# A change to a kernel

A Trainium2 kernel in raw Bass. Each change is traced through the code before it is run; then its result is given, and at the end why.

## The inputs

From the reference program:

~~~python
D_MODEL = 2048
BATCH = 1
SEQ = 256
DEPTH = 1
CHUNK = 64
Q_BLOCK = 128
HEAD_DIM = 128
N_HEADS = 4
BRANCH_W = N_HEADS * HEAD_DIM
N_BRANCH = 3
LEFT_CHUNKS = 8
BAND = (LEFT_CHUNKS + 1) * CHUNK
MAX_REL = 128
N_REL = 2 * MAX_REL + 1
QKVG_COLS = N_BRANCH * 4 * BRANCH_W
IN_COLS = QKVG_COLS + N_HEADS + N_BRANCH * D_MODEL
EPS = 1e-6
NEG = -1e30
CTX_LEN = 256
GRID_W = 64
N_DIR = 2
MIX_WIDTH = D_MODEL
GLA_HEADS = 4
GLA_WIDTH = MIX_WIDTH // 2
GLA_DV = GLA_WIDTH // GLA_HEADS
GLA_DK = GLA_DV // 2
GLA_LR = 16
GLA_NORMALIZER = 16.0
MLSTM_HEADS = 4
MLSTM_WIDTH = MIX_WIDTH - GLA_WIDTH
MLSTM_DV = MLSTM_WIDTH // MLSTM_HEADS
MLSTM_DK = MLSTM_DV // 2
D_FF = 128 * ((8 * D_MODEL // 3 + 127) // 128)
CONV_K = 3
PROJ_SIZES = (GLA_HEADS * GLA_DK, GLA_HEADS * GLA_DK, GLA_WIDTH, GLA_WIDTH, GLA_LR,
              MLSTM_HEADS * MLSTM_DK, MLSTM_HEADS * MLSTM_DK, MLSTM_WIDTH, MLSTM_WIDTH,
              N_DIR * 2 * MLSTM_HEADS)
PROJ_WIDTH = sum(PROJ_SIZES)
def setup_inputs(seed=0):
    out = dict(first_inputs(seed))
    for name, value in second_inputs(seed + 1).items():
        if name != "x":
            out[name + "_2"] = value
    return out
def setup_inputs(seed=0):
    import zlib
    import numpy as np
    out = dict(_drawn_inputs(seed))
    spreads = {}
    factors = {'norm_g': 5.242,
     'b_f': 51.096,
     'b_gate': 8.0,
     'qk_norm_g': 8.0,
     'b_mod_2': 18.256,
     'gla_g_norm_2': 26.152,
     'mlstm_g_norm_2': 200.0,
     'conv_b_2': 64.0,
     'ctx_2': 4.028,
     'c_ctx_2': 3.323,
     'g_norm1_2': 6.475,
     'g_norm2_2': 8.0,
     'gla_w_lr_2': 3.074,
     'gla_b_lr_2': 8.0}
    for name, (base, spread) in spreads.items():
        noise = np.random.default_rng([zlib.crc32(name.encode()), seed]).standard_normal(out[name].shape)
        drawn = base * np.exp(spread * noise) if base else spread * noise
        out[name] = __import__('jax').numpy.asarray(drawn.astype(out[name].dtype))
    for name, factor in factors.items():
        out[name] = (out[name] * factor).astype(out[name].dtype)
    return out
~~~

## The kernel

This version passes the check below. Parts that the changes do not touch are left out, as marked.

~~~python
import concourse.bass as bass
from concourse import mybir
import numpy as np
F32 = mybir.dt.float32
F32R = mybir.dt.float32r
I32 = mybir.dt.int32
ROOT_BITS = 0x5F3759DF
ALU = mybir.AluOpType
ACT = mybir.ActivationFunctionType
AX_X = mybir.AxisListType.X
P = 128
T = 256
RT = T // P
# ... lines 14 to 19 stand in the diff
HD = 128
HEADS = 4
BW = HEADS * HD
NBR = 3
MAX_REL = 128
CHUNK = 64
EPS = 1e-6
NEG = -1e30
SCALE = float(HD) ** -0.5
FF = 5504
FCH = FF // P
GDV = 256
NORMALIZER = 16.0
DC = D // NBLK
# ... lines 34 to 43 left out
U_FFN = U_OUT2 + DC * BU
# ... lines 45 to 49 left out
def constants():
    t = np.arange(P)
    row, col = t[:, None], t[None, :]
# ... lines 53 to 84 left out
GROUPS = ((0, 4), (4, 7))
GROUP_COLS = tuple(P * (hi - lo) for lo, hi in GROUPS)
def level_constants():
    t = np.arange(P)
    row, col = t[:, None], t[None, :]
    sums, pairs = [], []
    for d in range(2):
        for lo, hi in GROUPS:
            for key in range(2):
                for size in LEVEL_SIZES[lo:hi]:
                    half = size // 2
# ... lines 96 to 101 left out
                    cols = t[(t % size >= half) == (d == key)]
# ... lines 103 to 110 left out
HALF = P // 2
# ... lines 112 to 120 left out
MOD_BLOCKS = 8
# ... lines 122 to 125 left out
SUM_W = 2 * NBLK
FFN_SUMS = (6, 7)
# ... lines 128 to 140 left out
def pair_places():
    rows, row_loads, sums, sum_loads = {}, {}, {}, {}
    first = KC * (MOD_BLOCKS - 1)
# ... lines 144 to 153 left out
def sum_places():
    first = {2: (8 * B_OUT + 13, 20), 3: (8 * B_CTX + 4, 20), 4: (8 * B_CTX + 27, 20), 5: (8 * B_X + 2, 18)}
# ... lines 156 to 183 left out
Y_AHEAD = HEADS
# ... lines 185 to 200 left out
def build(nc, a):
# ... lines 202 to 231 left out
    sg = at("sg", [P, RT, NBLK], F32, 193.5)
# ... lines 233 to 249 left out
    stat = at("stat", [P, 64], F32, 206.625)
# ... lines 251 to 260 left out
    xres = at("xres", [P, RT, D], F32, 161.5)
# ... lines 262 to 300 left out
    gtb = at("gtb", [P, D], F32, 129.5)
    tmp_dn = at("tmp_dn", [P, RT, NBLK], F32, 191.5)
# ... lines 303 to 311 left out
    x2_sb = at("x2_sb", [P, RT, D], F32, 48)
    squares = at("squares", [P, RT, NBLK], F32, 195.5)
    gt2b = at("gt2b", [P, D], F32, 81)
# ... lines 315 to 318 left out
    gemm_ps = nc.alloc_psum_tensor("gemm_ps", [P, 2, RT, NBLK], F32)
    ps = nc.alloc_psum_tensor("ps", [P, 4, NBLK], F32)
# ... lines 321 to 327 left out
    mod_d = nc.dram_tensor("mod_d", [4, 2, MODC], F32, kind="Internal").ap()
# ... lines 329 to 333 left out
    def S(name):
        if name not in sems:
            sems[name] = nc.alloc_semaphore(name)
        return sems[name]
# ... lines 338 to 349 left out
    hi_done, lo_done, used = S("hi_done"), S("lo_done"), S("used")
    evac_act, evac_dve = S("evac_act"), S("evac_dve")
# ... lines 352 to 363 left out
        if use in ("x", "ctx"):
# ... lines 365 to 370 left out
    with nc.Block() as block:
        @block.sync
        def _(sp):
# ... lines 374 to 377 left out
            def row_unit(i):
# ... lines 379 to 381 left out
                row, col = UK * j, n * NBLK
                sp.dma_start(mraw[:, j % SLOTS], w_mod[:, row:row + UK, col:col + NBLK]).then_inc(mod_in[j % SLOTS], 16)
            def sum_unit(n, j):
# ... lines 385 to 390 left out
                src = w_mod[:, j, bass.ds(MOD_BLOCKS * NBLK + n * SUM_W, SUM_W)]
                dst = mraw_ffn[:, j % SLOTS] if n in FFN_SUMS else mraw[:, j % SLOTS].rearrange("p k c -> p (k c)")
                sp.dma_start(dst, src).then_inc(mod_in[j % SLOTS], 16)
            def units(w, q, col, first=0, count=BU, row=0, mod=None):
# ... lines 395 to 424 left out
            sp.dma_start(wf[:, :, 0:HEADS], w_in[:, :, QKVG_COLS:GATE0]).then_inc(S("wf_in"), 16)
            sp.wait_ge(S("rel_ext"), 1)
            sp.dma_start(ext_d, rel_ext).then_inc(S("rel_out"), 16)
# ... lines 428 to 430 left out
            sp.wait_ge(S("rel_out"), 16)
            sp.dma_start(ext_rows_d, ext_d.rearrange("h m -> (h m)").partition_broadcast(P)).then_inc(S("rel_out"), 16)
            for b in range(2, 12):
                units(w_in, 2 * b, b * NBLK, mod=fetches(b))
                if b == 2:
                    sp.wait_ge(S("rel_out"), 32)
                    diagonals = bass.AP(tensor=ext_rows_d.tensor, offset=P - 1, ap=[[HEADS * 384 - 1, P], [384, HEADS], [1, T]])
                    sp.dma_start(relb[:], diagonals).then_inc(S("rel_in"), 16)
            bg = a["b_gate"]
            for g in range(DC):
                if g >= 2:
                    sp.wait_ge(biased, g - 1)
                sp.dma_start(gate_bias[g % 2][:, :], bg[0, g * NBLK:(g + 1) * NBLK].partition_broadcast(P)).then_inc(gbias_in, 16)
# ... lines 444 to 448 left out
            for c in range(DC):
                for j in range(2):
                    sp.wait_ge(biased, DC + 2 * c + j - 1)
                    sp.dma_start(gate_bias[j][:, :], bg[0, (j + 1) * D + c * NBLK:(j + 1) * D + (c + 1) * NBLK].partition_broadcast(P)).then_inc(gbias_in, 16)
# ... lines 453 to 473 left out
            def ffn_units(q, f, n, mod=None):
                for i in range(BU):
                    slot = i % SLOTS
                    sp.wait_ge(lo_done, 4 * q + i + 1 - SLOTS)
                    dst = raw[:, slot, :, 0:2 * n].rearrange("p k (s c) -> p k s c", s=2)
                    for s in range(2):
                        sp.dma_start(dst[:, :, s], w_up2[:, UK * i:UK * i + UK, s, bass.ds(f, n)]).then_inc(raw_in[slot], 16)
                    if mod:
                        mod(i)
            def ffn_sum_unit(b, i):
                at = 2 * (b + 1 - FFN_FIRST) + (i - 3) // 2
                if i in (3, 5) and 0 <= at < 2 * KC:
                    sum_unit(FFN_SUMS[at // KC], at % KC)
            for b in range(FB - 1):
                ffn_units(U_FFN // SLOTS + 2 * b, T * b, T, lambda i: ffn_sum_unit(b, i))
            ffn_units(U_FFN // SLOTS + 2 * (FB - 1), T * (FB - 1), P)
            with sp.Fori(0, DC // 2) as i:
                for k in range(2):
                    for u in range(DU):
                        s = DU * k + u
# ... lines 494 to 507 stand in the diff
            def folding(dst, src, add=True):
                fold_steps[0] += 16
                if add:
                    pool.dma_start(dst, src, accum_op=ALU.add, max_dma_last_dim=4 * SUM_W).then_inc(mod_out, 16)
                else:
                    pool.dma_start(dst, src).then_inc(mod_out, 16)
                pool.wait_ge(mod_out, fold_steps[0])
            def halves(rows, last):
                while rows > last:
                    rows //= 2
                    folding(fold_d[0:rows], fold_d[rows:2 * rows])
            def group_leaves(kind, n):
                pool.wait_ge(sum_used, OPS_AHEAD(kind, n) + (ROW_OPS if kind == "rows" else KC))
# ... lines 521 to 526 left out
            def sum_folds(n):
                halves(P, 2)
                cols = mod_d[0, 0:1, MOD_BLOCKS * NBLK + n * SUM_W:MOD_BLOCKS * NBLK + (n + 1) * SUM_W]
# ... lines 530 to 534 left out
            def gate_bias(part):
                cols = slice(part * D, (part + 1) * D)
                pool.dma_start(mod_d[0, 0:1, cols], a["b_mod_2"][:, cols], accum_op=ALU.add).then_inc(S("row_bias"), 16)
# ... lines 538 to 545 left out
            pool.wait_ge(evac_dve, 12)
            pool.dma_start(xres[:], xv).then_inc(S("xres_in"), 16)
            for r in range(2):
                for v in range(2):
                    for g in range(4):
                        at_row = 64 * v + 16 * g
                        pool.dma_start(mvr[at_row:at_row + 16, r], mod_d[g, r, v * D:(v + 1) * D].rearrange("(j p) -> j p", p=P)).then_inc(S("mvr_in"), 16)
            pool.dma_start(mvb[:, :], a["b_mod_2"][0, 0:2 * D].rearrange("(j p) -> j p", p=P)).then_inc(S("mvr_in"), 16)
# ... lines 554 to 566 left out
            pool.wait_ge(evac_dve, 16)
            pool.dma_start(x1_d, xres[:]).then_inc(S("x1_out"), 16)
# ... lines 569 to 602 left out
            for n in range(4):
                pool.wait_ge(used, U_DOWN + 5 + 4 * n)
                rt, cols = n // 2, slice(n % 2 * D // 2, (n % 2 + 1) * D // 2)
# ... lines 606 to 608 left out
        def _(act):
# ... lines 610 to 620 left out
            def splits(q, lo, hi, ffn=False):
                for i in range(lo, hi):
                    split(q + i // SLOTS, i % SLOTS, ffn)
# ... lines 624 to 627 left out
            def scaled_rows(dst, src, c):
                for rt in range(RT):
                    cols = slice(c * NBLK, (c + 1) * NBLK)
# ... lines 631 to 687 left out
            def head_squares(seg, t, rt):
                act.wait_ge(evac_act, 4 * seg + t + 1)
                for h in range(HEADS):
                    col = head_col(t, rt, h)
                    lo = t * BW + h * HD
                    ins = act.activation(squared[:, :], br[seg % 2][:, rt, lo:lo + HD], ACT.Square,
                                         accum_out=head_stat[:, 0, col:col + 1])
# ... lines 695 to 698 left out
            def evict(seg, b):
                B = 4 * seg + b
                if seg == 3:
                    act.wait_ge(biased, b + 1)
                    act.activation(xn[:, :, b * NBLK:(b + 1) * NBLK], gemm_ps[:, B % 2], ACT.Sigmoid).then_inc(evac_act, 1)
# ... lines 704 to 711 left out
            for seg in range(4):
                for b in range(4):
                    B = 4 * seg + b
# ... lines 715 to 739 left out
            with act.Fori(0, DC) as c:
                q = U_PAIRS // SLOTS + 2 * PAIR // SLOTS * c
                for j in range(2):
                    splits(q, PAIR * j + 2, PAIR * j + BU + 3)
                    act.wait_ge(biased, DC + 2 * c + j + 1)
                    act.wait_ge(evac_dve, DC + 2 * c + j)
                    act.activation(sg[:], gemm_ps[:, 0] if j else ps[:, 0:2], ACT.Sigmoid).then_inc(evac_act, 1)
                    splits(q, PAIR * j + BU + 3, PAIR * j + PAIR + 2)
            def sums(src, rt):
                act.activation(xn[:, rt], src[:, rt], ACT.Square, accum_out=stat[:, 32 + rt:33 + rt])
                if rt == RT - 1:
                    act.activation(stat[:, 40:41], gbias[:, 0:1], ACT.Copy).then_inc(S("n_ss"), 1)
            sq_done = [0]
            def square_of(c, rt, src, junk):
                at_col = 48 + DC * rt + c
                sq_done[0] += 1
                act.activation(junk(rt), src[:, rt, c * NBLK:(c + 1) * NBLK], ACT.Square,
                               accum_out=stat[:, at_col:at_col + 1]).then_inc(S("sq_done"), 1)
                act.wait_ge(S("sq_done"), sq_done[0])
            def squares_of(c, src, junk):
# ... lines 760 to 770 stand in the diff
                        turned("merged", i - 2)
                    splits(U_OUT // SLOTS + 2 * c, i, 11 if c == DC - 1 and i == 9 else i + 1)
                    if c == 1 and i in (5, 8):
                        act.wait_ge(S("ctx_in"), 16 if i == 5 else 32)
                        act.wait_ge(evac_dve, 12)
# ... lines 776 to 781 left out
            for cb in range(6):
                for i in range(2, 10):
                    if cb or i > 2:
                        splits(U_CTX // SLOTS + 2 * cb, i, 11 if cb == 5 and i == 9 else i + 1)
                    if cb == 5:
                        turned("x1", i - 2)
                    if cb == 1 and i in (3, 6):
                        act.wait_ge(evac_dve, 16)
# ... lines 790 to 794 left out
                dst = cm if cb < 3 else cg
                act.activation(dst[:, :, cb % 3 * NBLK:(cb % 3 + 1) * NBLK], gemm_ps[:, (B_CTX + cb) % 2], ACT.Copy).then_inc(evac_act, 1)
            pre = sx[:, 0:2].rearrange("p a b -> p (a b)").rearrange("p (t d g h) -> p t d g h", t=4, d=2, g=2)
            sp8 = sx[:, 2].rearrange("p (t d h) -> p t d h", t=4, d=2)
            def step(s):
# ... lines 800 to 823 left out
                if s in (25, 26, 29, 30):
                    half = (s - 25) % 4
                    act.activation(spd[half][:], spd[half][:], ACT.Ln, bias=1.0).then_inc(S("g_sp"), 1)
# ... lines 827 to 870 left out
            def head_squares(g, summed):
                for rt in range(RT):
                    me(act.activation(hsq[:, rt], y[:, rt, g * GDV:(g + 1) * GDV], ACT.Square,
                                      accum_out=sx[:, 8, 8 * rt + g:8 * rt + g + 1]))
# ... lines 875 to 884 left out
            def gla_consume(k):
                h, v = k // 6, k % 6
                if v == 0 and h < HEADS:
                    bank = take()
# ... lines 889 to 891 left out
                    act.activation(gqT[:, h % 2, 1], bank[:, T:2 * T], ACT.Copy).then_inc(S("g_free"), 1)
                if v == 0 and h:
                    bank = take()
                    if h >= 2:
                        act.wait_ge(S("g_o"), 2 * (h - 1))
                    act.activation(sc[:, 2:4].rearrange("p r t -> p (r t)"), bank[:, 0:T], ACT.Copy).then_inc(S("g_free"), 1)
                if v in LEVEL_FILLS:
                    rt, g = LEVEL_FILLS[v]
                    lo, hi = GROUPS[g]
                    last_use = 5 * h + (1 + g if rt else g * 2 - 2)
                    for d in range(2):
                        bank = take()
                        if d == 0 and last_use > 0:
                            act.wait_ge(S("g_mult"), last_use)
                        src = bank[:, 0:GROUP_COLS[g]].rearrange("p (c l s) -> p c l s", c=2, s=HALF)
                        act.activation(lexp[:, :, lo:hi, 1 - d, :], src, ACT.Exp).then_inc(S("g_free"), 1)
# ... lines 908 to 911 left out
                if v == 4:
                    for rt in range(RT):
                        bank = take()
# ... lines 915 to 918 left out
            for xb in range(12):
# ... lines 920 to 926 left out
                at_col = ((xb + 2) % 4 if xb >= 8 else xb % 4) * NBLK
                dst = (xm, xg, gates)[xb // 4][:, :, at_col:at_col + NBLK]
# ... lines 929 to 931 left out
                act.activation(dst, gemm_ps[:, (B_X + xb) % 2],
                               ACT.Copy if xb < 8 else ACT.Sigmoid if xb < 10 else ACT.Silu).then_inc(evac_act, 1)
            for c in range(DC):
                for i in range(2, 8 if c == DC - 1 else 10):
                    if c == 0 and i - 2 >= Y_AHEAD:
                        turned("y", i - 2)
                    splits(U_OUT2 // SLOTS + 2 * c, i, i + 1)
                    if c == 0:
                        step(96 + i)
                    if c and i == 5:
                        act.wait_ge(evac_dve, 16 + c)
                        squares_of(c - 1, xres, lambda rt: y[:, rt, (c - 1) * NBLK:c * NBLK])
            def scaled_tile(rt, c):
                cols = slice(c * NBLK, (c + 1) * NBLK)
# ... lines 946 to 957 stand in the diff
                    act.activation(sil[:, 0:finish], acc[:, 0:finish], ACT.Silu).then_inc(S("f_sil"), 1)
                if i == 5 and finish:
                    act.wait_ge(S("f_fv"), b - 1)
                    act.activation(ft_hi[:, bass.ds((b - 2) * 2, finish)], fv[:, 0:finish], ACT.Copy).then_inc(S("f_hi"), 1)
                if i == 5 and start:
                    act.wait_ge(used, U_FFN + BU * b)
                    conv, gate = channel_banks(1 - par)
                    for f in range(start):
                        act.activation(gp[:, f, 1:5, 1:65], conv[:, f, 0:T].rearrange("p (y x) -> p y x", y=4), ACT.Copy)
                    act.activation(up_sb[:, 0:start], gate[:, 0:start, 0:T], ACT.Copy).then_inc(evac_act, 1)
                if i == 7 and start:
                    act.wait_ge(S("f_sums"), b)
                    for f in range(start):
                        fc = (b - 1) * 2 + f
                        ins = act.activation(acc[:, f].rearrange("p (y x) -> p y x", y=4), gp[:, f, 0:4, 0:64], ACT.Identity,
# ... lines 973 to 991 left out
            for i in range(2, 18):
                splits(U_DOWN // SLOTS, i, i + 1)
# ... lines 994 to 996 left out
            splits(U_DOWN // SLOTS, 18, DU + 4)
            for c in range(DC):
                if 0 < c < DC - 1:
                    splits(U_DOWN // SLOTS, DU * c + 4, DU * (c + 1) + 4)
                if c < DC - 1:
                    act.wait_ge(evac_dve, 21 + c)
# ... lines 1003 to 1013 stand in the diff
            def split(q, slot):
                dve.wait_ge(hi_done, 4 * q + slot + 1)
                n = columns(q)
                dve.tensor_tensor(w_lo[:, slot, :, 0:n], raw[:, slot, :, 0:n], w_hi[:, slot, :, 0:n].bitcast(F32),
                                  ALU.subtract).then_inc(lo_done, 1)
            def splits(q, lo, hi):
                for i in range(lo, hi):
                    split(q + i // SLOTS, i % SLOTS)
            def inverse_root(ss, r, mean_of, t, u):
                me(dve.tensor_scalar(t, ss, 1.0 / mean_of, EPS, ALU.mult, ALU.add))
                me(dve.tensor_scalar(r.bitcast(I32), t.bitcast(I32), -0.5, float(ROOT_BITS), ALU.mult, ALU.add))
# ... lines 1025 to 1031 left out
            def turned(use, g, scale=None, bias=None):
# ... lines 1033 to 1036 left out
                bank = ps[:, g % 2]
                value = turned_value(use, g)
                if scale is None:
                    dve.tensor_copy(value.rearrange("p a b -> p (a b)"), bank).then_inc(S("tr_val"), 1)
                else:
                    for k in range(UK):
                        kc = UK * g + k
                        b = bias[:, kc:kc + 1] if bias is not None else None
                        ins = dve.tensor_scalar(value[:, k], bank[:, k * T:(k + 1) * T], scale[:, kc:kc + 1], b,
                                                ALU.mult, ALU.add if bias is not None else ALU.bypass)
                    ins.then_inc(S("tr_val"), 1)
            def turned_rest(use, g):
                dve.wait_ge(S("tr_hi"), BU * tr_use[use] + g + 1)
                dve.tensor_tensor(a_lo[:, UK * g:UK * g + UK], turned_value(use, g),
                                  a_hi[:, UK * g:UK * g + UK].bitcast(F32), ALU.subtract).then_inc(S("tr_lo"), 1)
# ... lines 1052 to 1076 stand in the diff
            def q_and_k(hh):
                h = hh % HEADS
                return br[hh // HEADS % 2][:, :, 0:2 * BW].rearrange("p r (t c) -> p r t c", t=2)[:, :, :, h * HD:(h + 1) * HD]
            def head_roots(seg):
# ... lines 1081 to 1090 left out
            def head(hh, i):
# ... lines 1092 to 1099 left out
                if i == 6 and r < 2:
                    dve.wait_ge(S("h_L"), hh + 1)
                    for rt in range(RT):
                        part = pC[:, rt * T:rt * T + P * (rt + 1)]
# ... lines 1104 to 1110 left out
                    dve.tensor_scalar(stat[:, 16:18], stat[:, 18:20], -1.0, None, ALU.mult).then_inc(S("h_mx"), 1)
# ... lines 1112 to 1136 left out
            def block_rows(j):
                n, k = j // KC, j % KC
                place, tile, ahead = k // UK % SLOTS, tile_of("rows", n), OPS_AHEAD("rows", n)
# ... lines 1140 to 1155 left out
            def sum_row(n, j):
                place, tile, ahead = j % SLOTS, tile_of("sum", n), OPS_AHEAD("sum", n)
# ... lines 1158 to 1162 left out
                by = cs_kept[:, j:j + 1]
# ... lines 1164 to 1235 left out
            for seg in range(4):
                for b in range(4):
                    B = 4 * seg + b
# ... lines 1239 to 1378 left out
            def step(s):
# ... lines 1380 to 1465 left out
                if 34 <= s < 62:
# ... lines 1467 to 1503 left out
                    if i == 8:
# ... lines 1505 to 1511 left out
                        for d in range(2):
                            for rt in range(RT):
                                dst = y[:, rt, D // 2 + h * GDV:D // 2 + (h + 1) * GDV]
                                src = (pD, pA)[d][:, rt * GDV:(rt + 1) * GDV]
# ... lines 1516 to 1554 left out
            def gated(g):
                cols = slice(g * GDV, (g + 1) * GDV)
# ... lines 1557 to 1565 left out
            def gla_mult(k):
# ... lines 1567 to 1570 left out
                kk = lambda rt: gqT[:, h % 2, 1, rt * P:(rt + 1) * P]
# ... lines 1572 to 1627 left out
            for c in range(DC):
                for i in range(2, 8 if c == DC - 1 else 10):
                    if c == 0:
                        if i - 2 >= Y_AHEAD:
                            turned_rest("y", i - 2)
                        if Y_AHEAD <= i - 1 < BU:
                            turned("y", i - 1, vec[:, 0:16])
                    splits(U_OUT2 // SLOTS + 2 * c, i, i + 1)
                    if c == 0:
                        step(96 + i)
                    if c == 1 and i == 7:
                        dve.wait_ge(S("mv_ps"), 2)
                        mod_vectors(pC[:, 0:32], 124, vec[:, 32:48], pC[:, P:P + 32], parts=1)
                        dve.engine_nop().then_inc(S("mv_done"), 1)
                    if c == 2 and i == 6:
                        dve.wait_ge(S("cw_ps"), 1)
                        dve.tensor_copy(cw[:, :], pC[:, 0:10 * FCH]).then_inc(S("gp_zero"), 1)
                if c == 0:
# ... lines 1646 to 1660 stand in the diff
                cols = slice(c * NBLK, (c + 1) * NBLK)
                for rt in range(RT):
                    ins = dve.tensor_tensor(sg[:, rt], gemm_ps[:, c % 2, rt], gtb[:, cols], ALU.mult)
                me(ins)
                dve.tensor_tensor(xres[:, :, cols], xres[:, :, cols], sg[:], ALU.add).then_inc(evac_dve, 1)
            def ffn_hook(b, i, par, start, finish):
# ... lines 1667 to 1673 left out
                if i == 6 and start:
                    dve.wait_ge(evac_act, 42 + b)
                    conv, gate = channel_banks(1 - par)
# ... lines 1677 to 1679 left out
                    dve.tensor_tensor(up_sb[:, 0:start], up_sb[:, 0:start], gate[:, 0:start, T:2 * T], ALU.add).then_inc(S("f_sums"), 1)
# ... lines 1681 to 1694 left out
            def ffn_block(b, par, start=2, finish=2):
                for i in range(2, 10):
                    first = isinstance(b, int) and b == 0
# ... lines 1698 to 1703 left out
                    splits(U_FFN // SLOTS + 2 * b, i, i + 1)
                    ffn_hook(b, i, par, start, finish)
                    at = 2 * (b - FFN_FIRST) + (i - 3) // 2
                    if i in (3, 5) and 0 <= at < 2 * KC:
                        sum_row(FFN_SUMS[at // KC], at % KC)
# ... lines 1709 to 1714 left out
            for i in range(2, 18):
                splits(U_DOWN // SLOTS, i, i + 1)
                ffn_hook(22, i, 0, 0, 2)
                ffn_hook(22, i - 2, 0, 1, 0)
                ffn_hook(23, i - 10, 1, 0, 1)
            for c in range(DC):
# ... lines 1721 to 1727 stand in the diff
                if c == 0:
                    dve.wait_ge(S("gt2_in"), 16)
                    dve.wait_ge(S("x2_in"), 80)
                if c == DC - 1:
                    break
                dve.wait_ge(used, U_DOWN + DU * (c + 1))
                cols = slice(c * NBLK, (c + 1) * NBLK)
                for rt in range(RT):
# ... lines 1736 to 1758 stand in the diff
                        turning=None, turned=None,
                        turning_next=None, by_tile=0, ahead=0, next_turns=BU, out=None):
                if turning:
                    turned = turning[0]
                    for g in range(ahead, 2):
# ... lines 1764 to 1775 stand in the diff
                        pe.wait_ge(S("tr_lo"), BU * tr_use[turned] + i + 1)
                    kks = [kk for kk in range(UK) if UK * i + kk < chunks]
                    if i == units - by_tile:
                        for j in range(i, units):
                            pe.wait_ge(lo_done, u0 + j + 1)
                            for kk in range(UK):
# ... lines 1782 to 1791 stand in the diff
                    if turning_next and i < next_turns:
                        turn(*turning_next, i)
                    if after:
                        after(i)
            ROWS = ("ctx", "x1", "x2")
            def turn(use, src, first, g):
# ... lines 1798 to 1804 left out
                if use == "merged" and UK * g * P >= (DC - 1) * NBLK:
                    pe.wait_ge(evac_dve, 12)
                if use in ROWS:
                    pe.wait_ge(S("rows_set"), DC * ROWS.index(use) + UK * g * P // NBLK + 1)
                for k in range(UK):
                    for rt in range(RT):
# ... lines 1811 to 1813 left out
                        part = src[:, rt, from_col:from_col + P]
# ... lines 1815 to 1836 left out
            def rows(hh):
                r, h = hh // HEADS, hh % HEADS
                src = br[r % 2]
# ... lines 1840 to 1912 left out
            for seg in range(4):
                for b in range(4):
                    B = 4 * seg + b
# ... lines 1916 to 1928 left out
            for c in range(DC):
                B = B_UP0 + c
# ... lines 1931 to 2098 left out
            def gla_fill(k):
# ... lines 2100 to 2103 left out
                if v == 0 and h < HEADS:
# ... lines 2105 to 2107 left out
                    bank = give()
# ... lines 2109 to 2112 left out
                if v == 0 and 0 < h <= HEADS:
                    bank = give()
# ... lines 2115 to 2119 left out
                if v in LEVEL_FILLS:
# ... lines 2121 to 2123 left out
                    at_col = sum(GROUP_COLS[:g])
                    for d in range(2):
                        sums(give()[:, 0:GROUP_COLS[g]], rt, d, lsum[:, d, at_col:at_col + GROUP_COLS[g]]).then_inc(S("g_ps"), 1)
                if v == 4:
                    bank = give()
                    sums(bank[:, 0:2 * P], 0, 0, edge_sums[:, 0:2 * P])
                    sums(bank[:, 2 * P:3 * P], 0, 1, edge_sums[:, 3 * P:]).then_inc(S("g_ps"), 1)
                    bank = give()
                    sums(bank[:, 0:P], 1, 0, edge_sums[:, P:2 * P])
                    sums(bank[:, P:3 * P], 1, 1, edge_sums[:, 2 * P:]).then_inc(S("g_ps"), 1)
# ... lines 2134 to 2191 left out
            for c in range(DC):
                if c < 2:
                    pe.wait_ge(evac_act, 41 + c)
                else:
                    pe.wait_ge(evac_dve, 16 + c - 1)
                def after(u):
                    second_vectors(BU * c + u)
                product(U_OUT2 + BU * c, 0, c % 2, a_hi, a_lo, BU, after=after,
                        turning=("y", y, KC // 2) if c == 0 else None, ahead=Y_AHEAD, by_tile=SLOTS if c == DC - 1 else 0)
            def ffn_block(b, par, nf=2):
                if isinstance(b, int) and b == 0:
                    pe.wait_ge(evac_dve, 20)
                    for g in range(2):
                        turn("x2", y, 0, g)
                elif isinstance(b, int) and b == 1:
                    pe.wait_ge(S("tr_val"), TR("x2"))
# ... lines 2208 to 2210 left out
                for i in range(BU):
                    if isinstance(b, int) and b == 0:
                        pe.wait_ge(S("tr_lo"), BU * tr_use["x2"] + i + 1)
                    pe.wait_ge(lo_done, U_FFN + BU * b + i + 1)
                    tiles = [(banks[:, f], (side * nf + f) * P) for side, banks in enumerate(channel_banks(par)) for f in range(nf)]
                    for kk in range(UK):
                        k = UK * i + kk
                        for bank, c0 in tiles:
                            pe.matmul(bank.rearrange("p (a t) -> p a t", a=2), w_hi[:, i % SLOTS, kk, c0:c0 + P],
# ... lines 2220 to 2236 left out
            for c in range(DC):
                if c < 2:
                    pe.wait_ge(S("f_sums"), 21)
                else:
                    pe.wait_ge(evac_dve, 20 + c - 1)
                def after(u):
                    if c == 0 and u == 19:
                        pe.wait_ge(S("f_lo"), FB)
                product(U_DOWN + DU * c, (DU * c) % SLOTS, c % 2, ft_hi, ft_lo, DU, chunks=FCH, after=after,
                        by_tile=SLOTS if c == DC - 1 else 0)
_INS = [
    "x", "norm_g", "w_in", "b_f", "b_gate", "qk_norm_g", "rel_bias", "w_up", "w_out", "c_2", "ctx_2", "c_ctx_2",
    "w_mod_2", "b_mod_2", "g_norm1_2", "g_norm2_2", "w_in_2", "gla_w_lr_2", "gla_b_lr_2", "mlstm_b_gate_2",
    "gla_g_norm_2", "mlstm_g_norm_2", "w_out_2", "w_up_2", "conv_w_2", "conv_b_2", "w_down_2", "g_final_2",
]
_OUTS = [((1, T, D), "float32")]
def kernel(**inputs):
# ... lines 2254 to 2272 left out
~~~

## The check

Each version is built for the chip and then run in the instruction-level simulator with its race detector on. The run must end, and the outputs must be finite and agree with the reference within bounds. A version can fail by a data race, a semaphore race, a deadlock, NaN or inf, wrong values, a read of memory that it has not written, or a refusal by the build. The simulator fills memory that was never written with NaN and refuses most reads of bytes that still belong to an earlier tile. The race detector takes semaphore waits and drains, with what follows from them, as order. Queue order serves between TensorE's matmuls and transposes, except in the row-tile case below; on another engine it does not order a compute instruction's write after an earlier compute instruction's read, whatever the distance. It also counts as data races, when nothing orders them, two engines on one PSUM bank and 32-partition quadrant, reads included; two matmuls from different row tiles of one tiling mode into one bank and quadrant; and two Pool instructions in which different Q7 cores both read or both write the same 16 partitions, the cores being counted from each operand's start partition. A wait on an engine's compute instruction covers its earlier compute instructions. Most reads of SBUF or PSUM bytes last written under another tensor's name are refused, padding included.

## Change 1, to the kernel above

~~~diff
--- before.py
+++ after.py
@@ -14,6 +14,7 @@
 D = 2048
 KC = D // P
 NBLK = 512
+HALF_N = NBLK // 2
 UK = 2
 SLOTS = 4
 BU = KC // UK
@@ -494,14 +495,23 @@
                         q = U_DOWN // SLOTS + 2 * DU // SLOTS * i + s // SLOTS
                         rows = w_dn[:, UK * u:min(UK * u + UK, FCH), bass.ds((2 * i + k) * NBLK, NBLK)]
                         unit(q, s % SLOTS, rows)
-            for n in range(4):
-                rt, cols = n // 2, slice(n % 2 * D // 2, (n % 2 + 1) * D // 2)
-                if n % 2 == 0:
-                    sp.wait_ge(S("out_left"), rt + 1)
-                else:
-                    sp.wait_ge(S("out_right"), 2 * (rt + 1))
+            def out_store(rt, lo, hi):
+                cols = slice(lo * NBLK, hi * NBLK)
                 sp.dma_start(out_v[:, rt, cols], x2_sb[:, rt, cols]).then_inc(S("out_in"), 16)
-            sp.wait_ge(S("out_in"), 64)
+            sp.wait_ge(S("out_left"), 2)
+            out_store(0, 0, 2)
+            sp.wait_ge(S("out_left"), 3)
+            sp.wait_ge(S("out_right"), 1)
+            out_store(0, 2, 4)
+            sp.wait_ge(S("out_right"), 2)
+            out_store(1, 2, 3)
+            sp.wait_ge(S("out_left"), 4)
+            out_store(1, 0, 1)
+            sp.wait_ge(S("out_right"), 3)
+            out_store(1, 3, 4)
+            sp.wait_ge(S("out_left"), 5)
+            out_store(1, 1, 2)
+            sp.wait_ge(S("out_in"), 96)
         @block.gpsimd
         def _(pool):
             fold_steps = [0]
@@ -760,11 +770,19 @@
                 for rt in range(RT):
                     square_of(c, rt, src, junk)
             def last_square(rt, src, junk, nth):
-                if rt == 0:
-                    act.wait_ge(S("tile_in"), nth)
+                act.wait_ge(S("tile_in"), 2 * nth - 1)
+                square_of(DC - 1, rt, src, junk)
+            def half_square(half, src, junk, nth):
+                if half == 0:
+                    act.wait_ge(S("tile_in"), 2 * nth)
                 else:
                     act.wait_ge(evac_dve, 20 if nth == 1 else 20 + DC)
-                square_of(DC - 1, rt, src, junk)
+                lo = (DC - 1) * NBLK + HALF_N * half
+                at_col = (55, 58)[half]
+                sq_done[0] += 1
+                act.activation(junk(1)[:, HALF_N * half:HALF_N * (half + 1)], src[:, 1, lo:lo + HALF_N], ACT.Square,
+                               accum_out=stat[:, at_col:at_col + 1]).then_inc(S("sq_done"), 1)
+                act.wait_ge(S("sq_done"), sq_done[0])
             for c in range(DC):
                 for i in range(2, 10):
                     if c == 0:
@@ -946,12 +964,18 @@
                 ins = act.activation(y[:, rt, cols], xres[:, rt, cols], ACT.Identity, scale=stat[:, 34 + rt:35 + rt])
                 if rt == RT - 1:
                     ins.then_inc(S("rows_set"), 1)
-            for rt in range(RT):
-                last_square(rt, xres, lambda rt: y[:, rt, (DC - 1) * NBLK:DC * NBLK], 1)
-                splits(U_FFN // SLOTS, rt, rt + 1, ffn=True)
-                act.wait_ge(S("root_out"), rt + 1)
-                for c in range(2):
-                    scaled_tile(rt, c)
+            junk = lambda rt: y[:, rt, (DC - 1) * NBLK:DC * NBLK]
+            last_square(0, xres, junk, 1)
+            half_square(0, xres, junk, 1)
+            splits(U_FFN // SLOTS, 0, 1, ffn=True)
+            act.wait_ge(S("root_out"), 1)
+            for c in range(2):
+                scaled_tile(0, c)
+            half_square(1, xres, junk, 1)
+            splits(U_FFN // SLOTS, 1, 2, ffn=True)
+            act.wait_ge(S("root_out"), 2)
+            for c in range(2):
+                scaled_tile(1, c)
             def ffn_hook(b, i, par, start, finish):
                 if i == 3 and finish:
                     act.wait_ge(S("f_acc"), b - 1)
@@ -1003,11 +1027,20 @@
                     squares_of(c, x2_sb, lambda rt: squares[:, rt])
                 if c == DC - 2:
                     splits(U_DOWN // SLOTS, DU * (c + 1) + 4, DC * DU)
-            for rt in range(RT):
-                last_square(rt, x2_sb, lambda rt: squares[:, rt], 2)
-                act.wait_ge(S("root_out"), RT + rt + 1)
-                act.activation(x2_sb[:, rt, 0:D // 2], x2_sb[:, rt, 0:D // 2], ACT.Identity,
+            def scaled_block(rt, c):
+                cols = slice(c * NBLK, (c + 1) * NBLK)
+                act.activation(x2_sb[:, rt, cols], x2_sb[:, rt, cols], ACT.Identity,
                                scale=stat[:, 34 + rt:35 + rt]).then_inc(S("out_left"), 1)
+            last_square(0, x2_sb, lambda rt: squares[:, rt], 2)
+            half_square(0, x2_sb, lambda rt: squares[:, rt], 2)
+            act.wait_ge(S("root_out"), 3)
+            for c in range(2):
+                scaled_block(0, c)
+            half_square(1, x2_sb, lambda rt: squares[:, rt], 2)
+            scaled_block(0, 2)
+            act.wait_ge(S("root_out"), 4)
+            for c in range(2):
+                scaled_block(1, c)
         @block.vector
         def _(dve):
             me = Count(dve, S("dve_own"))
@@ -1052,25 +1085,33 @@
             def roots():
                 inverse_root(stat[:, 32:34], stat[:, 34:36], D, stat[:, 36:38], stat[:, 38:40])
                 dve.engine_nop().then_inc(S("root_set"), 1)
-            def sum_of_parts(nth):
-                dve.wait_ge(S("sq_done"), 2 * DC * nth)
-                me(dve.tensor_reduce(stat[:, 32:34], stat[:, 48:56].rearrange("p (r c) -> p r c", r=RT), AX_X, ALU.add))
-            def last_block(rt, dst, bank, gate, tmp):
-                cols = slice((DC - 1) * NBLK, D)
-                me(dve.tensor_tensor(tmp[:, rt], gemm_ps[:, bank, rt], gate[:, cols], ALU.mult))
-                ins = dve.tensor_tensor(dst[:, rt, cols], dst[:, rt, cols], tmp[:, rt], ALU.add)
-                ins.then_inc(evac_dve if rt else S("tile_in"), 1)
+            def last_block(rt, dst, bank, gate, tmp, lo=0, n=NBLK):
+                cols = slice((DC - 1) * NBLK + lo, (DC - 1) * NBLK + lo + n)
+                me(dve.tensor_tensor(tmp[:, rt, 0:n], gemm_ps[:, bank, rt, lo:lo + n], gate[:, cols], ALU.mult))
+                ins = dve.tensor_tensor(dst[:, rt, cols], dst[:, rt, cols], tmp[:, rt, 0:n], ALU.add)
+                ins.then_inc(evac_dve if lo else S("tile_in"), 1)
+            def root_ahead(rt, nth):
+                dve.wait_ge(S("sq_done"), (2 * DC + 1) * nth - (3 if rt == 0 else 1))
+                u = stat[:, 30 + rt:31 + rt]
+                me(dve.tensor_reduce(u, stat[:, 48 + DC * rt:48 + DC * rt + DC - 1 + rt], AX_X, ALU.add))
+                me(dve.tensor_scalar(stat[:, 24 + rt:25 + rt], u, 1.0 / D, EPS, ALU.mult, ALU.add))
+                for col, by in ((26, -0.5), (28, 0.375 ** 0.5)):
+                    ins = dve.tensor_scalar(stat[:, col + rt:col + rt + 1], stat[:, 24 + rt:25 + rt], by, None, ALU.mult)
+                me(ins)
             def tile_root(rt, nth):
-                dve.wait_ge(S("sq_done"), 2 * DC * nth - RT + 1 + rt)
-                r, t, u, h = (stat[:, c + rt:c + rt + 1] for c in (34, 36, 38, 56))
-                me(dve.tensor_reduce(u, stat[:, 48 + DC * rt:48 + DC * (rt + 1)], AX_X, ALU.add))
-                me(dve.tensor_scalar(t, u, 1.0 / D, EPS, ALU.mult, ALU.add))
-                me(dve.tensor_scalar(r.bitcast(I32), t.bitcast(I32), 1, None, ALU.logical_shift_right))
-                me(dve.tensor_scalar(r.bitcast(I32), r.bitcast(I32), -1.0, float(ROOT_BITS), ALU.mult, ALU.add))
-                me(dve.tensor_scalar(h, t, -0.5, None, ALU.mult))
-                for _ in range(3):
-                    me(dve.scalar_tensor_tensor(out=u, in0=r, scalar=h, in1=r, op0=ALU.mult, op1=ALU.mult))
-                    me(dve.scalar_tensor_tensor(out=r, in0=u, scalar=1.5, in1=r, op0=ALU.add, op1=ALU.mult))
+                dve.wait_ge(S("sq_done"), (2 * DC + 1) * nth - (2 if rt == 0 else 0))
+                r, t, u, h, c = (stat[:, col:col + 1] for col in (34 + rt, 36 + rt, 38 + rt, 59, 60))
+                last = stat[:, 51:52] if rt == 0 else stat[:, 58:59]
+                for out, col, by in ((t, 24, 1.0), (h, 26, -0.5), (c, 28, 0.375 ** 0.5)):
+                    ins = dve.scalar_tensor_tensor(out=out, in0=last, scalar=by / D, in1=stat[:, col + rt:col + rt + 1],
+                                                   op0=ALU.mult, op1=ALU.add)
+                me(ins)
+                me(dve.tensor_scalar(r.bitcast(I32), t.bitcast(I32), -0.5, float(ROOT_BITS), ALU.mult, ALU.add))
+                me(dve.scalar_tensor_tensor(out=u, in0=r, scalar=h, in1=r, op0=ALU.mult, op1=ALU.mult))
+                me(dve.scalar_tensor_tensor(out=r, in0=u, scalar=1.5, in1=r, op0=ALU.add, op1=ALU.mult))
+                me(dve.scalar_tensor_tensor(out=u, in0=r, scalar=c, in1=r, op0=ALU.mult, op1=ALU.mult))
+                me(dve.scalar_tensor_tensor(out=u, in0=u, scalar=-1.25 / 0.375 ** 0.5, in1=u, op0=ALU.add, op1=ALU.mult))
+                dve.scalar_tensor_tensor(out=r, in0=u, scalar=1.875, in1=r, op0=ALU.add, op1=ALU.mult).then_inc(S("root_out"), 1)
             def first_roots():
                 inverse_root(stat[:, 32:34], stat[:, 34:36], D, stat[:, 36:38], stat[:, 38:40])
                 dve.engine_nop().then_inc(S("n_root"), 1)
@@ -1646,15 +1687,17 @@
                     dve.wait_ge(S("gt1_in"), 16)
                     dve.wait_ge(S("xres_in2"), 16)
                 if c == DC - 1:
+                    root_ahead(0, 1)
                     dve.wait_ge(S("tile_ps"), 1)
                     last_block(0, xres, c % 2, gtb, sg)
                     tile_root(0, 1)
-                    dve.engine_nop().then_inc(S("root_out"), 1)
+                    dve.wait_ge(S("tile_ps"), 2)
+                    last_block(1, xres, c % 2, gtb, sg, 0, HALF_N)
+                    root_ahead(1, 1)
+                    splits(U_FFN // SLOTS, 0, 1)
                     dve.wait_ge(used, U_OUT2 + BU * DC)
-                    last_block(1, xres, c % 2, gtb, sg)
-                    splits(U_FFN // SLOTS, 0, 1)
+                    last_block(1, xres, c % 2, gtb, sg, HALF_N, HALF_N)
                     tile_root(1, 1)
-                    dve.engine_nop().then_inc(S("root_out"), 1)
                     splits(U_FFN // SLOTS, 1, 2)
                     continue
                 dve.wait_ge(used, U_OUT2 + BU * (c + 1))
@@ -1721,7 +1764,7 @@
                 if c:
                     splits(U_DOWN // SLOTS, DU * c + 2, DU * c + 10)
                     done = slice((c - 1) * NBLK, c * NBLK)
-                    dve.wait_ge(S("sq_done"), 2 * DC + 2 * c)
+                    dve.wait_ge(S("sq_done"), 2 * DC + 1 + 2 * c)
                     for rt in range(RT):
                         dve.tensor_tensor(x2_sb[:, rt, done], x2_sb[:, rt, done], gfin[:, done], ALU.mult).then_inc(S("g_done"), 1)
                 splits(U_DOWN // SLOTS, 18 if c == 0 else DU * c + 10, min(DU * (c + 1) + 2, DC * DU))
@@ -1736,23 +1779,27 @@
                     ins = dve.tensor_tensor(tmp_dn[:, rt], gemm_ps[:, c % 2, rt], gt2b[:, cols], ALU.mult)
                 me(ins)
                 dve.tensor_tensor(x2_sb[:, :, cols], x2_sb[:, :, cols], tmp_dn[:], ALU.add).then_inc(evac_dve, 1)
-            def scaled_right(rt):
-                third, last = slice(2 * NBLK, 3 * NBLK), slice(3 * NBLK, D)
-                root = stat[:, 34 + rt:35 + rt]
-                dve.tensor_scalar(x2_sb[:, rt, third], x2_sb[:, rt, third], root, None, ALU.mult).then_inc(S("out_right"), 1)
-                dve.scalar_tensor_tensor(out=x2_sb[:, rt, last], in0=x2_sb[:, rt, last], scalar=root,
+            def scaled_last(rt):
+                last = slice(3 * NBLK, D)
+                dve.scalar_tensor_tensor(out=x2_sb[:, rt, last], in0=x2_sb[:, rt, last], scalar=stat[:, 34 + rt:35 + rt],
                                          in1=gfin[:, last], op0=ALU.mult, op1=ALU.mult).then_inc(S("out_right"), 1)
             dve.wait_ge(S("g_done"), 2 * (DC - 1))
-            dve.wait_ge(S("tile_ps"), 2)
+            root_ahead(0, 2)
+            dve.wait_ge(S("tile_ps"), 3)
             last_block(0, x2_sb, (DC - 1) % 2, gt2b, tmp_dn)
             tile_root(0, 2)
-            dve.engine_nop().then_inc(S("root_out"), 1)
+            dve.wait_ge(S("tile_ps"), 4)
+            last_block(1, x2_sb, (DC - 1) % 2, gt2b, tmp_dn, 0, HALF_N)
+            root_ahead(1, 2)
             dve.wait_ge(used, U_END)
-            last_block(1, x2_sb, (DC - 1) % 2, gt2b, tmp_dn)
-            scaled_right(0)
+            last_block(1, x2_sb, (DC - 1) % 2, gt2b, tmp_dn, HALF_N, HALF_N)
+            dve.wait_ge(S("root_out"), 3)
+            scaled_last(0)
             tile_root(1, 2)
-            dve.engine_nop().then_inc(S("root_out"), 1)
-            scaled_right(1)
+            dve.wait_ge(S("root_out"), 4)
+            third = slice(2 * NBLK, 3 * NBLK)
+            dve.tensor_scalar(x2_sb[:, 1, third], x2_sb[:, 1, third], stat[:, 35:36], None, ALU.mult).then_inc(S("out_right"), 1)
+            scaled_last(1)
         @block.tensor
         def _(pe):
             def product(u0, slot0, bank, hi, lo, units, chunk0=0, after=None, chunks=None, n=NBLK,
@@ -1764,12 +1811,13 @@
                         turn(*turning, g)
                 chunks = chunks or units * UK
                 out = gemm_ps[:, bank] if out is None else out
-                def part_of_unit(i, kk, rt):
+                def part_of_unit(i, kk, rt, first=0, n=n):
                     k, slot = UK * i + kk, (slot0 + i) % SLOTS
                     for part, (x, w) in enumerate(((hi, w_hi), (hi, w_lo), (lo, w_hi))):
-                        mm = pe.matmul(out[:, rt, 0:n], x[:, chunk0 + k, rt * P:(rt + 1) * P], w[:, slot, kk, 0:n],
+                        mm = pe.matmul(out[:, rt, first:first + n], x[:, chunk0 + k, rt * P:(rt + 1) * P],
+                                       w[:, slot, kk, first:first + n],
                                        start=(k == 0 and part == 0),
-                                       stop=(k == chunks - 1 and part == 2))
+                                       stop=(k == chunks - 1 and part == 2), skip_group_check=by_tile > 0 and rt == 1)
                     return mm
                 for i in range(units):
                     if turned:
@@ -1782,10 +1830,18 @@
                                 if UK * j + kk < chunks:
                                     mm = part_of_unit(j, kk, 0)
                         mm.then_inc(S("tile_ps"), 1)
+                        for j in range(i, units):
+                            for kk in range(UK):
+                                if UK * j + kk < chunks:
+                                    mm = part_of_unit(j, kk, 1, 0, HALF_N)
+                        mm.then_inc(S("tile_ps"), 1)
                     pe.wait_ge(lo_done, u0 + i + 1)
                     for kk in kks:
-                        for rt in range(RT) if i < units - by_tile else (RT - 1,):
-                            mm = part_of_unit(i, kk, rt)
+                        if i < units - by_tile:
+                            for rt in range(RT):
+                                mm = part_of_unit(i, kk, rt)
+                        else:
+                            mm = part_of_unit(i, kk, 1, HALF_N, HALF_N)
                     mm.then_inc(used, 1)
                     if turning and max(ahead, 2) <= i + 2 < BU:
                         turn(*turning, i + 2)
~~~

### Trace

1. The hunks in order.
 - `HALF_N = 256`.
 - SP output stores: six stores in place of four, with new counts on `out_left`, `out_right` and `out_in` (96).
 - ACT `last_square`/`half_square`: `tile_in` counts, stat columns 55 and 58, `sq_done`.
 - ACT after the second output projection: order of squares, splits and scaled tiles.
 - ACT tail: `scaled_block`, `out_left` per block.
 - DVE `last_block` with `lo, n`; `root_ahead`; `tile_root` on stat columns 24-29, 34-39, 51, 58-60.
 - DVE at `c == DC - 1`: `tile_ps` 1 then 2, half blocks of `gemm_ps` row tile 1.
 - DVE `sq_done` offset in the down loop.
 - DVE tail: `scaled_last`, `tile_ps` 3 and 4.
 - PE `part_of_unit` with `first, n`, a new first-half pass over row tile 1, `skip_group_check`.

2. SP stores. `out_left` is incremented by `scaled_block` in the order (0,0), (0,1), (0,2), (1,0), (1,1), which gives 1 to 5. `out_right` comes from `scaled_last(0)`, then the third block of row 1, then `scaled_last(1)`, which gives 1 to 3. The store of (0, 0:2) waits for 2. The store of (0, 2:4) waits for left 3 and right 1. (1, 2) waits for right 2, (1, 0) for left 4, (1, 3) for right 3, and (1, 1) for left 5. Six stores of 16 make 96. All match.

3. `sq_done`. With DC = 4, the blocks c = 0 to 2 give 6 increments, `last_square(0)` the seventh, and the two halves the eighth and ninth, so 9 per pass. `root_ahead(0, 1)` waits for 9 - 3 = 6, `tile_root(0, 1)` for 7, `root_ahead(1, 1)` for 8, `tile_root(1, 1)` for 9. In pass two they are 15, 16, 17 and 18. The down loop waits for 9 + 2c, which covers the two squares of block c - 1. Consistent.

4. `tile_in`. `last_block` increments `evac_dve if lo else S("tile_in")`. Row 0 and the first half of row 1 give 1 and 2, and the second half gives `evac_dve`. ACT waits for 2·nth - 1 and then 2·nth, so 1 and 2, then 3 and 4. `evac_dve` still grows by one per column block, so the 20 and 20 + DC waits keep their meaning.

5. Stat columns. Row 0 squares go to 48 to 51. Row 1 goes to 52 to 54, with halves at 55 and 58. `root_ahead(0)` sums 48:51 and `tile_root(0)` adds 51. `root_ahead(1)` sums 52:56 and `tile_root(1)` adds 58. Partial values go to 24+rt, 26+rt, 28+rt and 30+rt, all distinct. Algebra: the root polynomial with z = t·r² is 1.875 - 1.25z + 0.375z². With c = sqrt(0.375)·t, u = sqrt(0.375)·z, and (u - 1.25/sqrt(0.375))·u = 0.375z² - 1.25z. Adding 1.875 and multiplying by r is the higher-order step. The h step is the usual 1.5 - 0.5·t·r². Values agree.

6. Could the shared columns 59 and 60 be rewritten too early? Their readers in `tile_root(0)` are followed by own-engine waits through `me`, and only the last instruction, which reads u and r, lacks one. `tile_root(1)` uses different r, t and u columns. For `sg[:, 1, 0:256]`, reused by the second half, the first half's reader increments `tile_in`, ACT then squares, and `root_ahead(1, 1)` waits for `sq_done` 8, so the rewrite is ordered.

7. Could the waits lock? In pass one, DVE needs `sq_done` 8 after `last_block(1, ..., 0, HALF_N)`. ACT reaches `half_square(0)` after `last_square(0)` and needs only `tile_in` 2. ACT then splits unit 0 and waits for `root_out` 1, already given by `tile_root(0)`. DVE's split of unit 0 follows that. PE's second halves need no DVE count beyond `lo_done`, already waited for. No cycle appears.

8. PE pass, `product(U_OUT2 + 24, ..., by_tile=4)` with `units = 8`. Units 0 to 3 run both row tiles at full width, with `start` at k = 0 only. At i = 4 the loop runs row tile 0 for units 4 to 7 and increments `tile_ps` to 1. It then runs `part_of_unit(j, kk, 1, 0, HALF_N)` for units 4 to 7 and increments to 2. It then goes on with `part_of_unit(i, kk, 1, HALF_N, HALF_N)` for i = 4 to 7. The new default `n=n` is 512 for the full-width call. No `start` falls in the half passes, so no written-bits are cleared.

9. Where do the halves lie? `gemm_ps` is `[P, 2, RT, NBLK]` in fp32, and one row tile is 512 × 4 = 2048 bytes per partition, exactly one bank. The old split into row tiles put the read of row 0 and the matmuls of row 1 in two banks. The halves of row 1, bytes 0 to 1023 and 1024 to 2047, share one bank, on all 128 partitions.

10. Who orders them? DVE runs `dve.wait_ge(S("tile_ps"), 2)` and then `last_block(1, xres, c % 2, gtb, sg, 0, HALF_N)`, which reads `gemm_ps[:, 1, 1, 0:256]`. After the increment to 2, PE only does `pe.wait_ge(lo_done, u0 + i + 1)`, a count that the pass over row tile 0 had already required, and writes `gemm_ps[:, 1, 1, 256:512]`. Does any PE wait cover the DVE read? Between these matmuls stand only `lo_done` waits for units 4 to 7, all satisfied; this call's `after` is `second_vectors(BU * c + u)`, whose body is left out. DVE waits for `used` only after its read, so its read is not held until those matmuls end either.
 The Trainium skill's PSUM page says that two engines on one bank and quadrant collide even at disjoint columns, and that hardware does not arbitrate. The check counts this as a data race. No printed line closes it.

11. The down projection repeats it: `tile_ps` 4, then `last_block(1, x2_sb, 1, gt2b, tmp_dn, 0, HALF_N)` against PE's second halves of row tile 1 for the last four of its 22 units. Its `after` waits only at c = 0.

12. Weighing. Counts, columns, polynomial and stores close. What remains is the DVE read of one half of a bank while TensorE accumulates into the other half, at two sites, unordered on every printed line. The forecast is a data race by PSUM bank conflict, first met at the end of the second output projection.

Verdict before the run: it fails with a data race (chance of passing: 5 in 100).

### Result

The version failed with a data race.

~~~text
PsumBankConflict: PSUM bank conflict (core 0): DVE READ(gemm_ps) and the earlier PE WRITE(gemm_ps) both use PSUM bank 3, partitions 0-31, and nothing orders them: the earlier instruction is PE instruction #5958 and engine DVE is only synchronized with PE instructions through #5934.
Prior Instruction I-16833 :  PE Matmult out=[dt.float32@gemm_ps_set+1792:[[2048, 128], [1, 256]]] in=[dt.float32r@w_hi_50_set+3840:[[4096, 128], [1, 256]], dt.float32r@a_both_52_set+8064:[[8192, 128], [1, 128]]] start_tensor_calc=False stop_tensor_calc=True tile_size=(128, 128) tile_position=(0, 0)  update:S[used]++1
Current Instruction I-8534 : DVE TensorTensor wait:S[tile_ps]>=2 out=[dt.float32@sg_79_set+512:[[1024, 128], [1, 256]]] in=[dt.float32@gemm_ps_set+1536:[[2048, 128], [1, 256]], dt.float32@gtb_147_set+1536:[[2048, 128], [1, 256]]] op=AluOpType.mult  update:S[dve_own]++1
~~~

## Trying a fix

Steps 9 and 10 found this fault. Bank 3 is `gemm_ps[:, 1, 1]`: DVE reads from +1536, PE writes from +1792. `tile_ps` 2 covers PE #5934; #5958 is 24 matmuls later, the last of four units' second halves. Step 11 names the same slip in the down projection.

~~~diff
--- before.py
+++ after.py
@@ -1805,5 +1805,5 @@
             def product(u0, slot0, bank, hi, lo, units, chunk0=0, after=None, chunks=None, n=NBLK,
                         turning=None, turned=None,
-                        turning_next=None, by_tile=0, ahead=0, next_turns=BU, out=None):
+                        turning_next=None, by_tile=0, ahead=0, next_turns=BU, out=None, half_read=0):
                 if turning:
                     turned = turning[0]
@@ -1836,4 +1836,5 @@
                                     mm = part_of_unit(j, kk, 1, 0, HALF_N)
                         mm.then_inc(S("tile_ps"), 1)
+                        pe.wait_ge(S("tile_in"), half_read)
                     pe.wait_ge(lo_done, u0 + i + 1)
                     for kk in kks:
@@ -2254,5 +2255,6 @@
                     second_vectors(BU * c + u)
                 product(U_OUT2 + BU * c, 0, c % 2, a_hi, a_lo, BU, after=after,
-                        turning=("y", y, KC // 2) if c == 0 else None, ahead=Y_AHEAD, by_tile=SLOTS if c == DC - 1 else 0)
+                        turning=("y", y, KC // 2) if c == 0 else None, ahead=Y_AHEAD, by_tile=SLOTS if c == DC - 1 else 0,
+                        half_read=2)
             def ffn_block(b, par, nf=2):
                 if isinstance(b, int) and b == 0:
@@ -2300,5 +2302,5 @@
                         pe.wait_ge(S("f_lo"), FB)
                 product(U_DOWN + DU * c, (DU * c) % SLOTS, c % 2, ft_hi, ft_lo, DU, chunks=FCH, after=after,
-                        by_tile=SLOTS if c == DC - 1 else 0)
+                        by_tile=SLOTS if c == DC - 1 else 0, half_read=4)
 _INS = [
     "x", "norm_g", "w_in", "b_f", "b_gate", "qk_norm_g", "rel_bias", "w_up", "w_out", "c_2", "ctx_2", "c_ctx_2",
~~~

`tile_in` reaches 2 and 4 only after DVE has read the first half, so the second-half matmuls follow that read at both sites; `used` orders the later read. The new risk is a deadlock. PE raises `tile_ps` before it waits, and DVE's path needs only that count, finished splits and ACT's square after `tile_in` 1 or 3. Half-width accumulation and the new root are still untested, so some risk remains. PE gives up overlap with that one read. Chance of passing: 86 in 100.

The patched version passed the check.

The run confirms that `tile_in` orders both sites without a deadlock; the patched version was not run on a chip. The patch cures the fault. "PE gives up overlap with that one read" is too small: the wait also spans `last_block(0, ...)`, `tile_root(0, ...)` where unfinished, and the half's add. "needs only" omits the six earlier squares, for which `root_ahead(0, ...)` waits on `sq_done`. Neither site's wait was tested alone.

## Why change 1 failed

The rule, in the check and on the Trainium skill's PSUM page, is bank and quadrant, not address. Before the change row tile 1 was read only after the `used` wait, and the early read of row tile 0 was in another bank.

A chip would be harmed where the two overlap: the page says such a pair raises `PSUM_COLLISION`, and the colliding reader mostly gets wrong data.

The trace in hindsight. Steps 9 and 10 decided it, and both hold. The first result confirms the site in the second output projection. That run did not report step 11's site in the down projection; the patched version orders it too, with `half_read=4`, and passed.

Step 10 met one left-out body, `second_vectors`; the message shows that nothing in it ordered the pair.

To carry over. When a change lets VectorE or ScalarE read part of a matmul result early, check whether the columns TensorE still writes lie in the same PSUM bank and quadrant; disjoint columns and a semaphore for the finished half do not order the rest.
